# Layer-norm stage: normalisation moved to the Scalar engine, modulation folded into the norm's gain and offset, and the residual stream rebuilt partly on GpSimd

A Trainium2 kernel in raw Bass, reviewed for correctness before it was run.

## The reference

~~~python
import math
import jax, jax.numpy as jnp
from jax import lax
import numpy as np
D_MODEL = 1024
BATCH = 1
SEQ = 512
DEPTH = 2
N_MIXERS = 2
DILATED_GROUPS = ((128, 1), (512, 4), (2048, 16))
N_DIL_GROUPS = len(DILATED_GROUPS)
A_HEADS = 16
A_HEAD_DIM = D_MODEL // A_HEADS
ATTN_BLOCK = 128
ROPE_THETA = 10000.0
GDN_HEADS = 8
GDN_HEAD_DIM = D_MODEL // GDN_HEADS
GDN_WIDTH = GDN_HEADS * GDN_HEAD_DIM
CONV_WIDTH = 4
GDN_CHUNK = 64
N_EXPERTS = 64
TOP_K = 8
N_EXPERT_GROUPS = 8
TOPK_GROUPS = 4
EXPERT_DIM = 256
SHARED_DIM = 256
ROUTED_SCALE = 2.5
MOE_BLOCK = 128
ALPHA = (2 * DEPTH) ** 0.25
BETA = (8 * DEPTH) ** -0.25
LN_EPS = 1e-5
RMS_EPS = 1e-6
kernel_name = "hybrid_dilated_attn_gdn_moe_deepnorm"
def layer_norm(x, g, b):
    xf = x.astype(jnp.float32)
    mu = jnp.mean(xf, -1, keepdims=True)
    var = jnp.mean(jnp.square(xf - mu), -1, keepdims=True)
    return ((xf - mu) * lax.rsqrt(var + LN_EPS) * g + b).astype(x.dtype)
def modulate(x, c, w_ada, b_ada):
    shift, scale, gate = jnp.split(c @ w_ada + b_ada, 3, axis=-1)
    h = x * (1.0 + scale[:, None, :]) + shift[:, None, :]
    return h, 1.0 + gate[:, None, :]
def deepnorm_residual(x, y, gate, g, b):
    return layer_norm(ALPHA * x + gate * y, g, b)
def rotary(t, positions):
    half = t.shape[-1] // 2
    inv_freq = ROPE_THETA ** (-jnp.arange(half, dtype=jnp.float32) / half)
    ang = positions.astype(jnp.float32)[..., None] * inv_freq
    cos = jnp.cos(ang)[:, :, None, :]
    sin = jnp.sin(ang)[:, :, None, :]
    t1 = t[..., :half].astype(jnp.float32)
    t2 = t[..., half:].astype(jnp.float32)
    return jnp.concatenate([t1 * cos - t2 * sin, t2 * cos + t1 * sin], axis=-1)
def dilated_window_attention(q, k, v, window, dil):
    B, H, S, hd = q.shape
    steps = window // dil
    assert steps <= ATTN_BLOCK
    span = dil * ATTN_BLOCK
    Sp = -(-S // span) * span
    L = Sp // dil
    nb = L // ATTN_BLOCK
    pad = ((0, 0), (0, 0), (0, Sp - S), (0, 0))
    def by_residue(t):
        return jnp.pad(t, pad).reshape(B, H, L, dil, hd).transpose(0, 1, 3, 2, 4)
    def kv_blocks(t):
        t = jnp.pad(by_residue(t), ((0, 0), (0, 0), (0, 0), (ATTN_BLOCK, 0), (0, 0)))
        t = t.reshape(B, H, dil, nb + 1, ATTN_BLOCK, hd)
        return jnp.concatenate([t[:, :, :, :-1], t[:, :, :, 1:]], axis=-2)
    qb = by_residue(q).reshape(B, H, dil, nb, ATTN_BLOCK, hd)
    kb = kv_blocks(k)
    vb = kv_blocks(v)
    s = jnp.einsum('bhrnqd,bhrnkd->bhrnqk', qb, kb)
    qi = jnp.arange(ATTN_BLOCK)[:, None]
    kj = jnp.arange(2 * ATTN_BLOCK)[None, :]
    dist = qi + ATTN_BLOCK - kj
    band = (dist >= 0) & (dist <= steps)
    before_start = (jnp.arange(nb)[:, None, None] == 0) & (kj[None] < ATTN_BLOCK)
    valid = band[None] & ~before_start
    s = jnp.where(valid, s, -jnp.inf)
    m = jnp.max(s, axis=-1, keepdims=True)
    p = jnp.exp(s - m)
    l = jnp.sum(p, axis=-1, keepdims=True)
    o = jnp.einsum('bhrnqk,bhrnkd->bhrnqd', p, vb) / l
    lse = (m + jnp.log(l))[..., 0]
    o = o.reshape(B, H, dil, L, hd).transpose(0, 1, 3, 2, 4).reshape(B, H, Sp, hd)[:, :, :S]
    lse = lse.reshape(B, H, dil, L).transpose(0, 1, 3, 2).reshape(B, H, Sp)[:, :, :S]
    return o, lse
def dilated_attention_mixer(h, positions, w_in, w_out):
    B, S, D = h.shape
    proj = (h @ w_in).reshape(B, S, N_DIL_GROUPS, 3, A_HEADS, A_HEAD_DIM)
    scale = A_HEAD_DIM ** -0.5
    outs, lses = [], []
    for gi, (window, dil) in enumerate(DILATED_GROUPS):
        q = (rotary(proj[:, :, gi, 0], positions) * scale).transpose(0, 2, 1, 3)
        k = rotary(proj[:, :, gi, 1], positions).transpose(0, 2, 1, 3)
        v = proj[:, :, gi, 2].astype(jnp.float32).transpose(0, 2, 1, 3)
        o, lse = dilated_window_attention(q, k, v, window, dil)
        outs.append(o)
        lses.append(lse)
    wts = jax.nn.softmax(jnp.stack(lses), axis=0)
    o = jnp.sum(wts[..., None] * jnp.stack(outs), axis=0)
    o = o.transpose(0, 2, 1, 3).reshape(B, S, A_HEADS * A_HEAD_DIM).astype(h.dtype)
    return o @ w_out
def causal_depthwise_conv(x, w):
    K = w.shape[0]
    S = x.shape[1]
    xp = jnp.pad(x, ((0, 0), (K - 1, 0), (0, 0)))
    y = xp[:, 0:S] * w[0]
    for j in range(1, K):
        y = y + xp[:, j:j + S] * w[j]
    return y
def l2_normalize(t):
    return t * lax.rsqrt(jnp.sum(jnp.square(t), -1, keepdims=True) + RMS_EPS)
def gated_delta_rule(q, k, v, g, beta):
    B, S, H, dk = q.shape
    dv = v.shape[-1]
    C = GDN_CHUNK
    N = S // C
    def chunks(t):
        t = jnp.moveaxis(t.astype(jnp.float32), 2, 1)
        return t.reshape((B, H, N, C) + t.shape[3:])
    q, k, v, g, beta = chunks(q), chunks(k), chunks(v), chunks(g), chunks(beta)
    gc = jnp.cumsum(g, axis=-1)
    causal = jnp.tril(jnp.ones((C, C), bool))
    strict = jnp.tril(jnp.ones((C, C), bool), -1)
    decay = jnp.exp(jnp.where(causal, gc[..., :, None] - gc[..., None, :], -jnp.inf))
    kb = k * beta[..., None]
    lower = jnp.where(strict, jnp.einsum('bhnid,bhnjd->bhnij', kb, k) * decay, 0.0)
    a_mat = lower + jnp.eye(C, dtype=jnp.float32)
    rhs = jnp.concatenate([v * beta[..., None], kb * jnp.exp(gc)[..., None]], axis=-1)
    sol = lax.linalg.triangular_solve(a_mat, rhs, left_side=True, lower=True,
                                      unit_diagonal=True)
    u, w = sol[..., :dv], sol[..., dv:]
    qk = jnp.einsum('bhnid,bhnjd->bhnij', q, k) * decay
    qg = q * jnp.exp(gc)[..., None]
    kdec = k * jnp.exp(gc[..., -1:] - gc)[..., None]
    glast = jnp.exp(gc[..., -1])
    def step(state, xs):
        u_n, w_n, qk_n, qg_n, kdec_n, gl_n = xs
        v_new = u_n - jnp.einsum('bhcd,bhde->bhce', w_n, state)
        o = (jnp.einsum('bhcd,bhde->bhce', qg_n, state)
             + jnp.einsum('bhij,bhje->bhie', qk_n, v_new))
        state = state * gl_n[..., None, None] + jnp.einsum('bhcd,bhce->bhde', kdec_n, v_new)
        return state, o
    xs = tuple(jnp.moveaxis(t, 2, 0) for t in (u, w, qk, qg, kdec, glast))
    _, o = lax.scan(step, jnp.zeros((B, H, dk, dv), jnp.float32), xs)
    return o.transpose(1, 0, 3, 2, 4).reshape(B, S, H, dv)
def gated_deltanet_mixer(h, w_in, conv_w, a_log, dt_bias, norm_w, w_out):
    B, S, D = h.shape
    H, dh, W = GDN_HEADS, GDN_HEAD_DIM, GDN_WIDTH
    proj = h @ w_in
    qkv = jax.nn.silu(causal_depthwise_conv(proj[..., :3 * W], conv_w))
    z = proj[..., 3 * W:4 * W].astype(jnp.float32).reshape(B, S, H, dh)
    a = proj[..., 4 * W:4 * W + H].astype(jnp.float32)
    b = proj[..., 4 * W + H:].astype(jnp.float32)
    qkv = qkv.astype(jnp.float32).reshape(B, S, 3, H, dh)
    q = l2_normalize(qkv[:, :, 0]) * dh ** -0.5
    k = l2_normalize(qkv[:, :, 1])
    v = qkv[:, :, 2]
    beta = jax.nn.sigmoid(b)
    g = -jnp.exp(a_log.astype(jnp.float32)) * jax.nn.softplus(a + dt_bias)
    o = gated_delta_rule(q, k, v, g, beta)
    o = o * lax.rsqrt(jnp.mean(jnp.square(o), -1, keepdims=True) + RMS_EPS) * norm_w
    o = o * jax.nn.silu(z)
    return o.reshape(B, S, W).astype(h.dtype) @ w_out
def swiglu(x, w1, w3, w2):
    return (jax.nn.silu(x @ w1) * (x @ w3)) @ w2
def moe(h, router_w, router_bias, w1, w3, w2, ws1, ws3, ws2):
    B, S, D = h.shape
    T = B * S
    xt = h.reshape(T, D)
    scores = jax.nn.sigmoid((xt @ router_w).astype(jnp.float32))
    biased = scores + router_bias.astype(jnp.float32)
    grp = biased.reshape(T, N_EXPERT_GROUPS, N_EXPERTS // N_EXPERT_GROUPS)
    gscore = jnp.sum(lax.top_k(grp, 2)[0], axis=-1)
    _, gidx = lax.top_k(gscore, TOPK_GROUPS)
    gmask = jnp.any(gidx[..., :, None] == jnp.arange(N_EXPERT_GROUPS), axis=-2)
    emask = jnp.repeat(gmask, N_EXPERTS // N_EXPERT_GROUPS, axis=-1)
    _, eidx = lax.top_k(jnp.where(emask, biased, -jnp.inf), TOP_K)
    gates = jnp.take_along_axis(scores, eidx, axis=-1)
    gates = gates / jnp.sum(gates, -1, keepdims=True) * ROUTED_SCALE
    n_assign = T * TOP_K
    flat_e = eidx.reshape(-1)
    flat_tok = jnp.repeat(jnp.arange(T, dtype=jnp.int32), TOP_K)
    flat_w = gates.reshape(-1)
    order = jnp.argsort(flat_e)
    se, stok, sw = flat_e[order], flat_tok[order], flat_w[order]
    counts = jnp.bincount(flat_e, length=N_EXPERTS)
    start = jnp.cumsum(counts) - counts
    padded = (counts + MOE_BLOCK - 1) // MOE_BLOCK * MOE_BLOCK
    pend = jnp.cumsum(padded)
    pstart = pend - padded
    dest = pstart[se] + jnp.arange(n_assign) - start[se]
    n_blocks = -(-n_assign // MOE_BLOCK) + N_EXPERTS
    P = n_blocks * MOE_BLOCK
    row_tok = jnp.full((P,), T, jnp.int32).at[dest].set(stok)
    row_w = jnp.zeros((P,), jnp.float32).at[dest].set(sw)
    blk_e = jnp.minimum(jnp.searchsorted(pend, jnp.arange(n_blocks) * MOE_BLOCK, side='right'),
                        N_EXPERTS - 1)
    x_pad = jnp.concatenate([xt, jnp.zeros((1, D), xt.dtype)], axis=0)
    def expert_block(acc, blk):
        tok, wt, e = blk
        y = swiglu(x_pad[tok], w1[e], w3[e], w2[e])
        return acc.at[tok].add(y * wt[:, None].astype(y.dtype)), None
    acc, _ = lax.scan(expert_block, jnp.zeros((T + 1, D), xt.dtype),
                      (row_tok.reshape(n_blocks, MOE_BLOCK),
                       row_w.reshape(n_blocks, MOE_BLOCK), blk_e))
    out = acc[:T] + swiglu(xt, ws1, ws3, ws2)
    return out.reshape(B, S, D)
def setup_inputs(seed: int = 0) -> dict:
    key = jax.random.key(seed)
    ks = jax.random.split(key, 24)
    D = D_MODEL
    n_a = (DEPTH + 1) // 2
    n_b = DEPTH // 2
    H = GDN_HEADS
    def nrm(k, shape, s):
        return jax.random.normal(k, shape, jnp.float32) * s
    x = nrm(ks[0], (BATCH, SEQ, D), 1.0)
    c = nrm(ks[1], (BATCH, D), 1.0)
    positions = jnp.broadcast_to(jnp.arange(SEQ, dtype=jnp.int32), (BATCH, SEQ))
    ada_w = nrm(ks[2], (DEPTH, 2, D, 3 * D), 0.1 * D ** -0.5)
    ada_b = nrm(ks[3], (DEPTH, 2, 3 * D), 0.02)
    ln_g = 1.0 + nrm(ks[4], (DEPTH, 2, D), 0.02)
    ln_b = nrm(ks[5], (DEPTH, 2, D), 0.02)
    attn_w_in = nrm(ks[6], (n_a, D, N_DIL_GROUPS * 3 * A_HEADS * A_HEAD_DIM), D ** -0.5)
    attn_w_out = nrm(ks[7], (n_a, A_HEADS * A_HEAD_DIM, D), BETA * (A_HEADS * A_HEAD_DIM) ** -0.5)
    gdn_w_in = nrm(ks[8], (n_b, D, 4 * GDN_WIDTH + 2 * H), D ** -0.5)
    gdn_conv_w = nrm(ks[9], (n_b, CONV_WIDTH, 3 * GDN_WIDTH), CONV_WIDTH ** -0.5)
    gdn_a_log = jnp.log(jax.random.uniform(ks[10], (n_b, H), jnp.float32, 1.0, 16.0))
    dt = jnp.exp(jax.random.uniform(ks[11], (n_b, H), jnp.float32,
                                    math.log(1e-3), math.log(1e-1)))
    gdn_dt_bias = jnp.log(jnp.expm1(dt))
    gdn_norm_w = 1.0 + nrm(ks[12], (n_b, GDN_HEAD_DIM), 0.02)
    gdn_w_out = nrm(ks[13], (n_b, GDN_WIDTH, D), BETA * GDN_WIDTH ** -0.5)
    router_w = nrm(ks[14], (DEPTH, D, N_EXPERTS), D ** -0.5)
    router_bias = nrm(ks[15], (DEPTH, N_EXPERTS), 0.01)
    expert_w1 = nrm(ks[16], (DEPTH, N_EXPERTS, D, EXPERT_DIM), D ** -0.5)
    expert_w3 = nrm(ks[17], (DEPTH, N_EXPERTS, D, EXPERT_DIM), D ** -0.5)
    expert_w2 = nrm(ks[18], (DEPTH, N_EXPERTS, EXPERT_DIM, D), BETA * EXPERT_DIM ** -0.5)
    shared_w1 = nrm(ks[19], (DEPTH, D, SHARED_DIM), D ** -0.5)
    shared_w3 = nrm(ks[20], (DEPTH, D, SHARED_DIM), D ** -0.5)
    shared_w2 = nrm(ks[21], (DEPTH, SHARED_DIM, D), BETA * SHARED_DIM ** -0.5)
    return {"x": x, "c": c, "positions": positions, "ada_w": ada_w, "ada_b": ada_b,
            "ln_g": ln_g, "ln_b": ln_b, "attn_w_in": attn_w_in, "attn_w_out": attn_w_out,
            "gdn_w_in": gdn_w_in, "gdn_conv_w": gdn_conv_w, "gdn_a_log": gdn_a_log,
            "gdn_dt_bias": gdn_dt_bias, "gdn_norm_w": gdn_norm_w, "gdn_w_out": gdn_w_out,
            "router_w": router_w, "router_bias": router_bias, "expert_w1": expert_w1,
            "expert_w3": expert_w3, "expert_w2": expert_w2, "shared_w1": shared_w1,
            "shared_w3": shared_w3, "shared_w2": shared_w2}
def reference(x, c, positions, ada_w, ada_b, ln_g, ln_b, attn_w_in, attn_w_out,
              gdn_w_in, gdn_conv_w, gdn_a_log, gdn_dt_bias, gdn_norm_w, gdn_w_out,
              router_w, router_bias, expert_w1, expert_w3, expert_w2,
              shared_w1, shared_w3, shared_w2):
    for i in range(DEPTH):
        j = i // N_MIXERS
        h, gate = modulate(x, c, ada_w[i, 0], ada_b[i, 0])
        if i % N_MIXERS == 0:
            y = dilated_attention_mixer(h, positions, attn_w_in[j], attn_w_out[j])
        else:
            y = gated_deltanet_mixer(h, gdn_w_in[j], gdn_conv_w[j], gdn_a_log[j],
                                     gdn_dt_bias[j], gdn_norm_w[j], gdn_w_out[j])
        x = deepnorm_residual(x, y, gate, ln_g[i, 0], ln_b[i, 0])
        h, gate = modulate(x, c, ada_w[i, 1], ada_b[i, 1])
        y = moe(h, router_w[i], router_bias[i], expert_w1[i], expert_w3[i], expert_w2[i],
                shared_w1[i], shared_w3[i], shared_w2[i])
        x = deepnorm_residual(x, y, gate, ln_g[i, 1], ln_b[i, 1])
    return x
_drawn_inputs = setup_inputs
def setup_inputs(seed=0):
    import zlib
    import numpy as np
    out = dict(_drawn_inputs(seed))
    spreads = {}
    factors = {'gdn_norm_w': 3.587}
    for name, (base, spread) in spreads.items():
        noise = np.random.default_rng([zlib.crc32(name.encode()), seed]).standard_normal(out[name].shape)
        drawn = base * np.exp(spread * noise) if base else spread * noise
        out[name] = __import__('jax').numpy.asarray(drawn.astype(out[name].dtype))
    for name, factor in factors.items():
        out[name] = (out[name] * factor).astype(out[name].dtype)
    return out
~~~

## The kernel before

This version passed the check below.

Parts that the change does not touch are left out, as marked.

~~~python
from contextlib import ExitStack
import numpy as np
import concourse.bass as bass
from concourse import mybir
F32 = mybir.dt.float32
BF16 = mybir.dt.bfloat16
I32 = mybir.dt.int32
U32 = mybir.dt.uint32
ALU = mybir.AluOpType
ACT = mybir.ActivationFunctionType
AX = mybir.AxisListType
P = 128
SEQ, D = 512, 1024
TT = SEQ // P
KT = D // P
DEPTH = 2
ALPHA = (2 * DEPTH) ** 0.25
LN_EPS, RMS_EPS = 1e-5, 1e-6
NEG = -1e30
HEADS, HD = 16, 64
GROUPS = 3
WINDOW0 = 128
QUADS = HEADS // 4
QF = 4 * HD
RES = 4
ROPE_THETA = 10000.0
GH, GD = 8, 128
CONV = 4
NE, TOPK, NG, TOPG = 64, 8, 8, 4
ED = 256
CAP = P
OVB = SEQ * TOPK // (CAP + 1)
ROUTED_SCALE = 2.5
class Stage:
    def __init__(self, nc, tag):
        self.nc, self.tag, self.ctx, self.sems = nc, tag, ExitStack(), []
    def sb(self, name, shape, dt=F32):
        return self.ctx.enter_context(self.nc.sbuf_tensor(f"{self.tag}_{name}", shape, dt))
    def ps(self, name, shape, dt=F32):
        return self.ctx.enter_context(self.nc.psum_tensor(f"{self.tag}_{name}", shape, dt))
    def sem(self, name):
        s = self.ctx.enter_context(self.nc.semaphore(f"{self.tag}_{name}"))
        self.sems.append(s)
        return s
    def close(self, gathers=False):
        if gathers:
            self.nc.gpsimd.dma_reset()
        for s in self.sems:
            self.nc.gpsimd.sem_clear(s)
        self.nc.all_engine_barrier()
        self.ctx.close()
# ... lines 52 to 62 left out
def alloc_core(nc, ctx):
    c = Core()
    def sb(name, shape, dt=F32):
        return ctx.enter_context(nc.sbuf_tensor(f"core_{name}", shape, dt))
# ... lines 67 to 74 left out
def setup_stage(nc, c, A):
    st = Stage(nc, "setup")
    loaded, filled, selected = st.sem("loaded"), st.sem("filled"), st.sem("selected")
    with nc.Block() as block:
# ... lines 79 to 83 left out
        def _(dve):
# ... lines 85 to 87 left out
            dve.wait_ge(loaded, 32)
        @block.gpsimd
        def _(pool):
            pool.wait_ge(filled, 3)
# ... lines 92 to 97 left out
class AdaRows:
    TURNS = 4
    QA = 3 * D // TURNS
    def __init__(self, nc, c, st, A, mods, rows, slots):
# ... lines 102 to 107 left out
        self.w_in = [st.sem(f"ada_w_in{s}") for s in range(slots)]
        (self.asked, self.used, self.summed, self.ready, self.bias_in, self.stored) = [
            st.sem("ada_" + x) for x in "asked used summed ready bias_in stored".split()]
        self.aw = [A["ada_w"][m // 2, m % 2].rearrange("(p k) n -> p k n", k=KT) for m in mods]
        self.bias = A["ada_b"].rearrange("l s n -> (l s) n")
    def load(self, pool, i, j):
        pool.wait_ge(self.used, self.steps * i + j + 1)
# ... lines 115 to 120 left out
    def add(self, dve, i, j):
        m, k, s = j // KT, j % KT, j % self.slots
        dve.wait_ge(self.w_in[s], 16 * (self.steps // self.slots) * i + 16 * (j // self.slots + 1))
        if k == 0:
            dve.wait_ge(self.summed, self.n * i + m + 1)
            ins = self.nc.vector.tensor_scalar(self.acc[:, m], self.w[:, s], self.c.c[:, k:k + 1], None, ALU.mult)
        else:
            dve.wait_ge(self.used, self.steps * i + j + self.slots)
            ins = self.nc.vector.scalar_tensor_tensor(out=self.acc[:, m], in0=self.w[:, s], scalar=self.c.c[:, k:k + 1],
                                                      in1=self.acc[:, m], op0=ALU.mult, op1=ALU.add)
        ins.then_inc(self.used, 1)
    def total(self, pe, i, m, outs):
        half = self.QA // 2
        pe.wait_ge(self.used, self.steps * i + KT * (m + 1) + self.slots)
        for n, out in enumerate(outs):
            last = self.nc.tensor.matmul(out, self.c.ones[:], self.acc[:, m, n * half:(n + 1) * half], start=True, stop=True)
        last.then_inc(self.summed, 1)
    def finish(self, dve, i, m, outs):
        half = self.QA // 2
        dve.wait_ge(self.bias_in, 16 * i + 16)
        dve.wait_ge(self.summed, self.n * i + m + 1 + self.n)
        for n, out in enumerate(outs):
            r = self.row[:, m, n * half:(n + 1) * half]
            self.nc.vector.tensor_tensor(r, out[0:1], r, ALU.add).then_inc(self.ready, 1)
    def cols(self, t, i):
        return t[self.first:self.first + self.n, bass.ds(i * self.QA, self.QA)].rearrange("(a m) n -> a m n", a=1)
    def load_bias(self, sp, i):
        sp.wait_ge(self.stored, 16 * i + 16)
        sp.sem_inc(self.asked, 1)
        sp.dma_start(self.row[:], self.cols(self.bias, i)).then_inc(self.bias_in, 16)
    def store(self, sp, i):
        sp.wait_ge(self.ready, 2 * self.n * i + 2 * self.n)
        sp.sem_inc(self.asked, 1)
        sp.dma_start(self.cols(self.rows, i), self.row[:]).then_inc(self.stored, 16)
def norm_stage(nc, c, A, norm, mod, ada_rows=None, h_rows=None, out=None, weights=None):
    direct = mod is not None and ada_rows is None
    st = Stage(nc, f"norm{norm}")
    SLOTS = 2
    sem = st.sem
    rows_in, x_out, h_out = sem("rows_in"), sem("x_out"), sem("h_out")
    bias_in = sem("bias_in")
    w_in = [sem(f"w_in{i}") for i in range(SLOTS)]
    spread = sem("spread")
    w_used, ada_sum, ada_ready = sem("w_used"), sem("ada_sum"), sem("ada_ready")
    dve_step, var_ready, std_ready = sem("dve_step"), sem("var_ready"), sem("std_ready")
    x_ready, h_ready, turned, laid = sem("x_ready"), sem("h_ready"), sem("turned"), sem("laid")
    if norm is not None:
        g = st.sb("g", [P, D])
        b = st.sb("b", [P, D])
        stats = st.sb("stats", [P, TT, 2, 6])
        mv = st.sb("mv", [P, TT, 2])
        std = st.sb("std", [P, TT])
        eps = st.sb("eps", [P, 1])
        xn = st.sb("xn", [P, 2, D])
    if direct:
        w = st.sb("w", [P, SLOTS, 3 * D])
        bias = st.sb("bias", [P, 3 * D])
        cb = st.sb("cb", [P, KT, P])
        ada_ps = [st.ps(f"ada{n}", [P, 512]) for n in range(6)]
    if mod is not None:
        h = st.sb("h", [P, TT, D])
        tp = [st.ps(f"tp{n}", [P, 4, P]) for n in range(2)]
        aw = A["ada_w"][mod // 2, mod % 2].rearrange("(p k) n -> p k n", k=KT)
    def row(t, i):
        return t[i // 2, i % 2].rearrange("(a n) -> a n", a=1).partition_broadcast(P)
    with nc.Block() as block:
        @block.sync
        def _(sp):
            if weights is not None:
                if norm is not None:
                    sp.wait_ge(rows_in, 32)
                sp.wait_ge(bias_in, 16)
                weights.load_early(sp)
            if direct:
                for k in range(KT):
                    if k >= SLOTS:
                        sp.wait_ge(w_used, k - SLOTS + 1)
                    sp.dma_start(w[:, k % SLOTS], aw[:, k]).then_inc(w_in[k % SLOTS], 16)
            for t in range(TT):
                if h_rows is not None:
                    sp.wait_ge(h_ready, t + 1)
                    sp.dma_start(h_rows[t * P:(t + 1) * P, :], h[:, t]).then_inc(h_out, 16)
                if out is not None:
                    sp.wait_ge(x_ready, t + 1)
                    sp.dma_start(out[0, t * P:(t + 1) * P, :], c.x[:, t]).then_inc(x_out, 16)
            if h_rows is not None:
                sp.wait_ge(h_out, 16 * TT)
            if out is not None:
                sp.wait_ge(x_out, 16 * TT)
        @block.scalar
        def _(act):
            if norm is not None:
                act.dma_start(g[:], row(A["ln_g"], norm)).then_inc(rows_in, 16)
                act.dma_start(b[:], row(A["ln_b"], norm)).then_inc(rows_in, 16)
            if direct:
                act.dma_start(bias[:], row(A["ada_b"], mod)).then_inc(bias_in, 16)
            elif mod is not None:
                act.dma_start(c.ada[:].rearrange("p a n -> p (a n)"),
                              ada_rows[mod].rearrange("(a n) -> a n", a=1).partition_broadcast(P)).then_inc(bias_in, 16)
            if norm is not None:
                for t in range(TT):
                    act.wait_ge(var_ready, t + 1)
                    nc.scalar.activation(std[:, t:t + 1], mv[:, t, 1:2], ACT.Sqrt, bias=eps[:]).then_inc(std_ready, 1)
            if mod is not None:
                for t in range(TT):
                    for q in range(2):
                        act.wait_ge(turned, 2 * t + q + 1)
                        nc.scalar.copy(c.hT[:, 4 * q:4 * q + 4, t * P:(t + 1) * P], tp[q][:]).then_inc(laid, 1)
                act.wait_ge(laid, 2 * TT)
        @block.vector
        def _(dve):
            ch = Chain(dve, dve_step)
            if direct:
                nc.vector.tensor_copy(cb[:], c.c[:].rearrange("p (k o) -> p k o", o=1).broadcast_to([P, KT, P])).then_inc(spread, 1)
            if norm is not None:
                ch.do(nc.vector.memset(eps[:], LN_EPS))
                for t in range(TT):
                    for q in range(2):
                        ch.do(nc.vector.bn_stats(stats[:, t, q], c.x[:, t, q * 512:(q + 1) * 512]))
                ch.sync()
                for t in range(TT):
                    nc.vector.bn_aggr(mv[:, t], stats[:, t]).then_inc(var_ready, 1)
                dve.wait_ge(var_ready, TT)
                dve.wait_ge(std_ready, TT)
                ch.do(nc.vector.reciprocal(std[:], std[:]))
                dve.wait_ge(rows_in, 32)
                ch.sync()
                for t in range(TT):
                    ch.do(nc.vector.tensor_scalar(xn[:, t % 2], c.x[:, t], mv[:, t, 0:1], std[:, t:t + 1],
                                                  ALU.subtract, ALU.mult))
                    ch.sync()
                    ch.do(nc.vector.tensor_tensor(xn[:, t % 2], xn[:, t % 2], g[:], ALU.mult))
                    ch.sync()
                    nc.vector.tensor_tensor(c.x[:, t], xn[:, t % 2], b[:], ALU.add).then_inc(x_ready, 1)
                dve.wait_ge(x_ready, TT)
            if mod is not None:
                dve.wait_ge(bias_in, 16)
                if direct:
                    dve.wait_ge(ada_sum, 1)
                    for n in range(6):
                        nc.vector.tensor_tensor(c.ada[:, n // 2, n % 2 * 512:(n % 2 + 1) * 512], ada_ps[n][:],
                                                bias[:, n * 512:(n + 1) * 512], ALU.add).then_inc(ada_ready, 1)
                    dve.wait_ge(ada_ready, 6)
                for t in range(TT):
                    ch.do(nc.vector.scalar_tensor_tensor(out=h[:, t], in0=c.ada[:, 1], scalar=1.0, in1=c.x[:, t],
                                                         op0=ALU.add, op1=ALU.mult))
                    ch.sync()
                    nc.vector.tensor_tensor(h[:, t], h[:, t], c.ada[:, 0], ALU.add).then_inc(h_ready, 1)
                dve.wait_ge(h_ready, TT)
        @block.tensor
        def _(pe):
            if direct:
                pe.wait_ge(spread, 1)
                for k in range(KT):
                    pe.wait_ge(w_in[k % SLOTS], 16 * (k // SLOTS + 1))
                    for n in range(6):
                        last = nc.tensor.matmul(ada_ps[n][:], cb[:, k], w[:, k % SLOTS, n * 512:(n + 1) * 512],
                                                start=k == 0, stop=k == KT - 1)
                    last.then_inc(w_used if k < KT - 1 else ada_sum, 1)
            if mod is not None:
                for t in range(TT):
                    pe.wait_ge(h_ready, t + 1)
                    for q in range(2):
                        if t:
                            pe.wait_ge(laid, 2 * t - 1 + q)
                        for k in range(4):
                            last = nc.tensor.transpose(tp[q][:, k], h[:, t, 4 * q + k::KT], c.ident[:])
                        last.then_inc(turned, 1)
    st.close()
def attention_stage(nc, c, A, ada_rows):
    st = Stage(nc, "attn")
    SLOTS = 3
    CH = 3 * GROUPS
    NPROJ = 2 * CH
    PC = 2 * SLOTS
    NROT = 4 * GROUPS
    UNITS = 4 * RES
    KEYS = SEQ + 2 * P
    C1, C2 = 6.28125, float(np.float32(0.0019350051879882812))
    C3 = float(2 * np.pi - C1 - C2)
    ROUND = 12582912.0
    w = st.sb("w", [P, SLOTS, KT, QF])
    v = st.sb("v", [P, GROUPS, TT, QF])
    q = st.sb("q", [P, GROUPS, 2, 2, SEQ])
    k = st.sb("k", [P, GROUPS, 2, SEQ])
    raw = st.sb("raw", [P, 2, SEQ])
    swp = st.sb("swp", [P, 2, SEQ])
    rot = st.sb("rot", [P, 2, SEQ])
    cos = st.sb("cos", [P, SEQ])
    sin = st.sb("sin", [P, SEQ])
    mask = st.sb("mask", [P, RES, KEYS])
    sm = st.sb("sm", [P, 2, KEYS])
    prob = st.sb("prob", [P, 2, KEYS])
    probT = st.sb("probT", [P, 2, KEYS])
    o = st.sb("o", [P, 2, P])
    oT = st.sb("oT", [P, KT, SEQ])
    small = st.sb("small", [P, 12])
    top = small[:, 0:2]
    bias = small[:, 2:4]
    den = small[:, 4:8]
    rden = small[:, 8:12]
# ... lines 322 to 338 left out
    oT_done, oT_ready = sem("oT_done"), sem("oT_ready")
    dve_step, pool_step, tables_in, angle_ready = sem("dve_step"), sem("pool_step"), sem("tables_in"), sem("angle_ready")
    sin_ready, diff_ready, parity_ready, mask_ready = sem("sin_ready"), sem("diff_ready"), sem("parity_ready"), sem("mask_ready")
    turn_seen = sem("turn_seen")
    y_done, y_used = sem("y_done"), sem("y_used")
    DVE_T = NROT // 2 + 2 * NROT + UNITS
# ... lines 345 to 353 left out
    with nc.Block() as block:
        @block.sync
        def _(sp):
            sp.sem_inc(ada.stored, 16)
            with sp.Fori(0, QUADS) as i:
                ada.load_bias(sp, i)
                for n, (g, s) in enumerate(chunks):
                    sp.wait_ge(proj_done, NPROJ * i + 2 * n + 2)
                    sp.sem_inc(turn_seen, 1)
                    sp.dma_start(w[:, n % SLOTS], w_dram[:, :, g, s, bass.ds(i * QF, QF)]).then_inc(w_in[n % SLOTS], 16)
                ada.store(sp, i)
            for n in range(4):
                if n < SLOTS:
                    sp.wait_ge(proj_done, NPROJ * QUADS + 2 * n + 2)
                else:
                    sp.wait_ge(y_done, TT * (n - SLOTS + 1))
                sp.dma_start(w[:, n % SLOTS], wo_dram[:, :, n * QF:(n + 1) * QF]).then_inc(w_in[n % SLOTS], 16)
            sp.wait_ge(ada.stored, 16 * QUADS + 16)
        @block.scalar
        def _(act):
# ... lines 374 to 376 left out
            nc.scalar.activation(sin[:], raw[:, 0], ACT.Sin).then_inc(sin_ready, 1)
            nc.scalar.activation(cos[:], raw[:, 1], ACT.Sin, scale=-1.0, bias=halfpi[:]).then_inc(sin_ready, 1)
            act.sem_inc(proj_free, 2)
            act.sem_inc(pT_ready, 1)
            with act.Fori(0, QUADS) as i:
                n = m = 0
                for g, s in chunks:
                    for half_ in range(2):
                        act.wait_ge(proj_done, NPROJ * i + n + 1 + PC)
                        if s == 2:
                            nc.scalar.copy(v[:, g, 2 * half_:2 * half_ + 2, :],
                                           proj[n % 2][:].rearrange("p (t f) -> p t f", f=QF)).then_inc(proj_free, 1)
                        else:
                            act.wait_ge(rot_done, NROT * i + m + 1)
                            nc.scalar.copy(raw[:, m % 2], proj[n % 2][:]).then_inc(proj_free, 1)
# ... lines 392 to 398 left out
                for step in range(UNITS + 1):
# ... lines 400 to 405 left out
                    if u < UNITS:
                        act.wait_ge(bias_ready, UNITS * i + u + 1)
                        act.wait_ge(tp_done, UNITS * i + u + 1)
                        nc.scalar.activation(prob[:, u % 2], sm[:, u % 2], ACT.Exp, bias=bias[:, u % 2:u % 2 + 1],
                                             scale=HD ** -0.5, accum_out=den[:, u % 4:u % 4 + 1]).then_inc(p_ready, 1)
        @block.gpsimd
        def _(pool):
            ch = Chain(pool, pool_step)
            ch.do(pool.iota(diff[:], pattern=[[-1, P]], base=P, channel_multiplier=1))
            ch.do(pool.memset(mask[:, :, 0:SEQ + P], 0.0))
# ... lines 416 to 437 left out
        def _(dve):
# ... lines 439 to 444 left out
            ch.do(nc.vector.memset(halfpi[:], float(np.pi / 2)))
            dve.wait_ge(pool_step, 2)
            ch.do(nc.vector.tensor_single_scalar(diff[:], diff[:], 3, ALU.bitwise_and))
            ch.sync()
# ... lines 449 to 454 left out
            ch.sync()
            ch.do(nc.vector.tensor_scalar(turns, turns, ROUND, None, ALU.subtract))
            ch.sync()
            for part, src in ((C1, ang), (C2, rest), (C3, rest)):
# ... lines 459 to 469 left out
            with dve.Fori(0, QUADS) as i:
                ch = Chain(dve, dve_step, DVE_T * i + first)
                m = 0
                for g in range(GROUPS):
                    for s in range(2):
                        for pair in range(2):
# ... lines 476 to 482 left out
                            if s == 0:
                                for hh in range(2):
# ... lines 485 to 487 left out
                                    if hh == 0:
                                        ch.do(ins)
                            else:
                                to = k[:, g, pair]
                                if g == 0:
                                    ins = nc.vector.tensor_tensor(to, rot[:, 0], rot[:, 1], ALU.add)
                                else:
                                    ins = nc.vector.tensor_tensor(to.rearrange("p (r j) -> p j r", r=RES), a, b, ALU.add)
                            ins.then_inc(rot_done, 1)
# ... lines 497 to 503 left out
                for step in range(UNITS + 4):
                    u = step
                    if u < UNITS:
# ... lines 507 to 515 left out
                        dve.wait_ge(sm_ready, UNITS * i + u + 2)
                        nc.vector.tensor_scalar(bias[:, u % 2:u % 2 + 1], top[:, u % 2:u % 2 + 1], -HD ** -0.5, None,
                                                ALU.mult).then_inc(bias_ready, 1)
                    u = step - 2
# ... lines 520 to 527 left out
                    u = step - 3
                    if u >= 0 and u % 2:
                        pair, r = u // 8, u // 2 % RES
                        dve.wait_ge(oT_done, UNITS // 2 * i + u // 2 + 1)
# ... lines 532 to 547 left out
        def _(pe):
# ... lines 549 to 552 left out
            with pe.Fori(0, QUADS) as i:
                n = 0
                for j, (g, s) in enumerate(chunks):
                    pe.wait_ge(w_in[j % SLOTS], 16 * (CH // SLOTS) * i + 16 * (j // SLOTS + 1))
                    for half_ in range(2):
                        pe.wait_ge(proj_free, NPROJ * i + n + 1)
                        if s == 2:
                            for t in range(2 * half_, 2 * half_ + 2):
                                toks = slice(t * P, (t + 1) * P) if g == 0 else slice(t, SEQ, RES)
                                for kk in range(KT):
                                    last = nc.tensor.matmul(proj[n % 2][:, t % 2 * QF:(t % 2 + 1) * QF],
                                                            c.hT[:, kk, toks], w[:, j % SLOTS, kk], start=kk == 0, stop=kk == KT - 1)
                        else:
                            for kk in range(KT):
                                last = nc.tensor.matmul(proj[n % 2][:], w[:, j % SLOTS, kk, half_ * P:(half_ + 1) * P],
# ... lines 568 to 574 left out
                for step in range(UNITS + 4):
# ... lines 576 to 595 left out
                    if 0 <= u < UNITS:
# ... lines 597 to 601 left out
                        for b in range(6):
                            g, t = (0, b) if b < 4 else (b - 3, r)
                            last = nc.tensor.matmul(pv[:, 0:P], probT[:, u % 2, b * P:(b + 1) * P],
                                                    v[:, g, t, pair * P:(pair + 1) * P], start=b == 0, stop=b == 5)
                        last.then_inc(pv_done, 1)
                    u = step - 3
                    if u >= 0 and u % 2:
                        pe.wait_ge(o_ready, UNITS * i + u + 2)
                        if u > 1:
# ... lines 611 to 624 left out
class ExpertWeights:
    EARLY = 3
# ... lines 627 to 642 left out
    def load_up(self, sp, e, slot, done):
        for a, src in enumerate(self.up_dram):
            sp.dma_start(self.up_slot(slot, a), src[:, bass.ds(e, 1)].rearrange("p a n -> p (a n)")).then_inc(done, 16)
    def load_down(self, sp, e, slot, done):
# ... lines 647 to 655 left out
def moe_stage(nc, c, A, l, h_rows, y_rows, ew):
    st = Stage(nc, f"moe{l}")
    BIG = 1e5
    PICKED = 1e30
# ... lines 660 to 724 left out
    YG = 2
    NYG = 4
# ... lines 727 to 731 left out
    FIRST, LAST = "first", "last"
# ... lines 733 to 748 left out
    def column(t, e, where):
        return t[:, :, bass.ds(e, 1)] if where is None else t[:, :, e:e + 1]
    with nc.Block() as block:
        @block.sync
        def _(sp):
# ... lines 754 to 767 left out
            sp.wait_ge(h_done, NE + 1)
            for a, name in enumerate(("shared_w1", "shared_w3")):
                sp.dma_start(ew.up_slot(2, a), A[name][l].rearrange("(p k) n -> p (k n)", k=KT)).then_inc(sh_in, 16)
            sp.wait_ge(y_done, NE + 1)
# ... lines 772 to 790 left out
        def _(act):
# ... lines 792 to 794 left out
            nc.scalar.activation(sg[:], pi[:, 0:TT * NE].rearrange("p (t e) -> p t e", e=NE), ACT.Sigmoid).then_inc(sg_ready, 1)
            def turned(k, slot):
                act.wait_ge(tx_done, 2 * k + 2)
                nc.scalar.copy(xT[:, slot, 0:4], tx[0][:]).then_inc(xT_act, 1)
# ... lines 799 to 801 left out
            def step(i, u, where):
# ... lines 803 to 805 left out
                if where != LAST or u < 2:
                    turned(e + 2, b)
                if where != LAST or u < 3:
                    silu(e + 1, 1 - b)
# ... lines 810 to 814 left out
            act.sem_inc(y_ready, 1)
            turned(0, 0), silu(0, 0), turned(1, 1)
            for_all_steps(act, step)
            act.wait_ge(y_out[0], 16 * (NE // 2))
# ... lines 819 to 832 left out
            for t in range(TT):
# ... lines 834 to 839 left out
                nc.scalar.copy(hT2[:, t % 2], th[:]).then_inc(sh_hT, 1)
        @block.gpsimd
        def _(pool):
            pool.iota(ii[:], pattern=[[1, P]], base=0, channel_multiplier=0).then_inc(iota_ready, 1)
# ... lines 844 to 892 left out
        def _(dve):
# ... lines 894 to 945 left out
            ch.sync()
            ch.do(nc.vector.tensor_tensor(kth[:], kth[:], self32[:], ALU.subtract))
            ch.sync()
            dve.wait_ge(consts, 4)
# ... lines 950 to 962 left out
            def to_write(s):
                with nc.allow_low_precision(reason="sums of small integers"):
                    return nc.vector.tensor_reduce(yidx[:, s:s + 1], pi[:, 2:5], AX.X, ALU.add)
            def turned(k, slot):
                dve.wait_ge(tx_done, 2 * k + 2)
                nc.vector.tensor_copy(xT[:, slot, 4:8], tx[1][:]).then_inc(xT_dve, 1)
# ... lines 969 to 978 left out
            one_hot(pos[:, :, 3:4], 1).then_inc(hot_ready, 1)
            turned(0, 0), turned(1, 1), product(0, 0)
            def step(i, u, where):
                e, b = 4 * i + u, u % 2
# ... lines 983 to 987 left out
                if where != LAST or u < 2:
                    turned(e + 2, b)
                if where != LAST or u < 3:
                    product(e + 1, 1 - b)
                if where == FIRST:
                    gates(u)
                if where != LAST or u < 1:
                    if where != FIRST or u:
                        dve.wait_ge(y_out[1 - b], 32 * i + 16 * ((u + 1) // 2))
                    to_write((u + 3) % 4).then_inc(idx_ready, 1)
                if where == FIRST and u == 3:
                    further_blocks()
            def gates(t):
# ... lines 1001 to 1011 left out
            def further_blocks():
# ... lines 1013 to 1039 left out
                ch.sync()
                ch.do(nc.vector.tensor_tensor(ovf[:, 1], iota[:, 0:OVB], ovf[:, 1], ALU.subtract))
                ch.sync()
                ch.do(nc.vector.tensor_scalar(ovf[:, 1], ovf[:, 1], float(CAP), float(CAP), ALU.mult, ALU.add))
# ... lines 1044 to 1051 left out
            def block(j):
                e = dve.value_load(ovi[0:1, bass.ds(j, 1)], min_val=0, max_val=NE - 1)
                nc.vector.tensor_scalar(pcol[:], pos[:, :, bass.ds(e, 1)].rearrange("p t a -> p (t a)"),
                                        ovf[:, 1, bass.ds(j, 1)], None, ALU.subtract).then_inc(ov["pcol"], 1)
                dve.wait_ge(ov["pcol"], j + 1)
                one_hot(pcol[:].rearrange("p (t o) -> p t o", o=1), 0).then_inc(ov["hot"], 1)
# ... lines 1058 to 1068 left out
            for t in range(TT):
                a = acc[:, t % 2]
                for k in range(TOPK):
# ... lines 1072 to 1074 left out
                    if k == 0:
                        nc.vector.tensor_scalar(a, src, by, None, ALU.mult).then_inc(yg_used, 1)
                    else:
                        nc.vector.scalar_tensor_tensor(out=a, in0=src, scalar=by, in1=a, op0=ALU.mult, op1=ALU.add).then_inc(yg_used, 1)
                    dve.wait_ge(yg_used, n + 1)
# ... lines 1080 to 1088 left out
        def _(pe):
# ... lines 1090 to 1123 left out
            for tt in range(TT):
                for s in range(tt + 1):
                    nc.tensor.matmul(pr[:, tt * NE:(tt + 1) * NE], before[:] if s == tt else onesb[:], sel[:, s],
                                     start=s == 0, stop=s == tt)
            for s in range(TT):
# ... lines 1129 to 1148 left out
            def step(i, u, where):
                e, b = 4 * i + u, u % 2
                if where != LAST or u < 1:
                    pe.wait_ge(hot_ready, e + 5)
                    pe.wait_ge(idx_ready, 2 * e + 6)
                    at = (lambda t: num[:, t, bass.ds(e + 3, 1)].rearrange("p a n -> p (a n)")) if where is None else \
                        (lambda t: num[:, t, e + 3])
                    rows(1 - b, at, idx_done)
# ... lines 1157 to 1204 left out
def delta_stage(nc, c, A, ada_rows):
    st = Stage(nc, "gdn")
    HP = 2
    TURNS = GH // HP
    PF = HP * GD
    KINDS = 4
    K_, Q_, V_, Z_ = 1, 0, 2, 3
    NCONV = 3 * HP
    W = GH * GD
    TH = TT * GH
    BASE = 16
    LEVELS = (16, 32, 64)
# ... lines 1217 to 1225 left out
    nw = st.sb("nw", [P, 1])
    eps = st.sb("eps", [P, 1])
    dtb = st.sb("dtb", [P, GH])
    alog = st.sb("alog", [P, GH])
    soft = st.sb("soft", [P, 5, TT, GH])
    tab = st.sb("tab", [P, 7, TT, GH])
    G_, NGC, NBEG, KD, BE, NBE, GL = range(7)
# ... lines 1233 to 1239 left out
    S = st.sb("S", [P, HP, 2, P])
# ... lines 1241 to 1248 left out
    BELOW, ABOVE, LINK, CAUSAL = 0, 1, 2, 5
# ... lines 1250 to 1254 left out
    ab_done, ab_copied, ab_turned, conv_turned = sem("ab_done"), sem("ab_copied"), sem("ab_turned"), sem("conv_turned")
    x_ready, act_small, g_ready, gc_done, kd_arg, tab_ready = (sem("x_ready"), sem("act_small"), sem("g_ready"), sem("gc_done"),
                                                               sem("kd_arg"), sem("tab_ready"))
    k_ln, q_ln, o_ln = sem("k_ln"), sem("q_ln"), sem("o_ln")
# ... lines 1259 to 1290 left out
    with nc.Block() as block:
        @block.sync
        def _(sp):
            sp.dma_start(wab[:], w_dram[:, :, 4 * W:4 * W + 2 * GH]).then_inc(abw_in, 16)
            sp.sem_inc(ada.stored, 16)
            with sp.Fori(0, TURNS) as i:
                ada.load_bias(sp, i)
                for n, kind in enumerate(order):
                    sp.wait_ge(proj_done, 2 * KINDS * i + 2 * n + 2)
                    sp.sem_inc(w_asked, 1)
                    sp.dma_start(w[:, n % 2], w_dram[:, :, bass.ds(i * PF + kind * W, PF)]).then_inc(w_in[n % 2], 16)
                ada.store(sp, i)
            for n in range(4):
                if n < 2:
                    sp.wait_ge(proj_done, 2 * KINDS * TURNS + 2 * n + 2)
                else:
                    sp.wait_ge(out_done, TT * (n - 1))
                sp.dma_start(w[:, n % 2], wo_dram[:, :, n * PF:(n + 1) * PF]).then_inc(w_in[n % 2], 16)
            sp.wait_ge(ada.stored, 16 * TURNS + 16)
        @block.scalar
        def _(act):
# ... lines 1312 to 1322 left out
            nc.scalar.activation(alog[:], alog[:], ACT.Exp).then_inc(act_small, 1)
            act.wait_ge(x_ready, 1)
            nc.scalar.activation(soft[:, 1], soft[:, 1], ACT.Exp, scale=-1.0).then_inc(act_small, 1)
            act.wait_ge(x_ready, 2)
            nc.scalar.activation(soft[:, 3], soft[:, 2], ACT.Ln).then_inc(act_small, 1)
            act.wait_ge(gc_done, 1)
# ... lines 1329 to 1335 left out
            with act.Fori(0, TURNS) as i:
# ... lines 1337 to 1345 left out
                for h in range(HP):
                    act.wait_ge(kk_norm, 2 * i + h + 1)
                    nc.scalar.activation(E1[h][:], ps[h][1][:], ACT.Ln, bias=eps[:]).then_inc(k_ln, 1)
                copy_raw(4)
                for h in range(HP):
                    act.wait_ge(q_norm, 2 * i + h + 1)
                    nc.scalar.activation(E0[h][:], ps[h][2][:], ACT.Ln, bias=eps[:]).then_inc(q_ln, 1)
                for h in range(HP):
                    act.wait_ge(k_ln, 2 * i + h + 1)
                    nc.scalar.activation(E1[h][:], E1[h][:], ACT.Exp, scale=-0.5).then_inc(k_rs, 1)
                for h in range(HP):
                    act.wait_ge(q_ln, 2 * i + h + 1)
                    nc.scalar.activation(E0[h][:], E0[h][:], ACT.Exp, scale=-0.5).then_inc(q_rs, 1)
                for h in range(HP):
                    n = 2 * i + h + 1
                    act.wait_ge(masked, n)
                    nc.scalar.activation(qg[h][:], ps[h][0][:], ACT.Exp).then_inc(eg_row, 1)
                    for t in range(TT):
                        last = nc.scalar.activation(dT[h][:, t], P1[h][:, t], ACT.Exp, bias=cur[:, NGC, t, h:h + 1])
                    last.then_inc(dT_ready, 1)
                silu(4, vT[0]), copy_raw(5), silu(5, vT[1])
                for h in range(HP):
                    act.wait_ge(proj_done, 2 * KINDS * i + 6 + h + 5)
                    nc.scalar.activation(flat(zs[h]), pj[h][:], ACT.Silu).then_inc(proj_free, 1)
                for s, (pd, qd) in enumerate(((P1, Q1), (P0, Q0), (P1, None))):
                    for h in range(HP):
                        act.wait_ge(pw_done[s], 2 * i + h + 1)
                        if s == 1:
                            act.wait_ge(E_first, 2 * i + h + 1)
                        last = nc.scalar.copy(pd[h][:], ps[h][1][:])
                        if qd is not None:
                            last = nc.scalar.copy(qd[h][:], ps[h][2][:])
                        last.then_inc(pw_ready[s], 1)
# ... lines 1379 to 1391 left out
                for h in range(HP):
                    act.wait_ge(o_done, 2 * i + h + 1)
                    nc.scalar.activation(P1[h][:], ps[h][0][:], ACT.Square, scale=GD ** -0.5).then_inc(o_sq, 1)
                for h in range(HP):
                    act.wait_ge(o_norm, 2 * i + h + 1)
                    nc.scalar.activation(Q1[h][:], ps[h][1][:], ACT.Ln, bias=eps[:]).then_inc(o_ln, 1)
                for h in range(HP):
                    act.wait_ge(o_ln, 2 * i + h + 1)
                    nc.scalar.activation(Q1[h][:], Q1[h][:], ACT.Exp, scale=-0.5).then_inc(o_rs, 1)
        @block.gpsimd
        def _(pool):
            pool.wait_ge(tab_ready, 1)
            with pool.Fori(0, TURNS) as i:
# ... lines 1405 to 1422 left out
                for j in range(2, 6):
                    ada.load(pool, i, j)
                for s, dst in enumerate((P0, P1, P0)):
                    for h in range(HP):
                        pool.wait_ge((e_done[1], e_done[2], y_done_[0])[s], 2 * i + h + 1)
# ... lines 1428 to 1433 left out
        def _(dve):
# ... lines 1435 to 1438 left out
            ch.do(nc.vector.memset(raw[:, :, 0:CONV - 1], 0.0))
            ch.do(nc.vector.memset(eps[:], RMS_EPS))
            dve.wait_ge(small_in, 64)
            dve.wait_ge(conv_turned, 1)
# ... lines 1443 to 1447 left out
            ch.sync()
            nc.vector.scalar_tensor_tensor(out=e, in0=x, scalar=-1.0, in1=x, op0=ALU.mult, op1=ALU.max).then_inc(x_ready, 1)
            dve.wait_ge(act_small, 3)
            nc.vector.tensor_scalar(u, e, 1.0, None, ALU.add).then_inc(x_ready, 1)
            dve.wait_ge(x_ready, 2)
            ch.do(nc.vector.tensor_scalar(fix, u, -1.0, None, ALU.add))
            ch.sync()
            ch.do(nc.vector.tensor_tensor(fix, e, fix, ALU.subtract))
            dve.wait_ge(act_small, 4)
            ch.do(nc.vector.reciprocal(u, u))
# ... lines 1458 to 1478 left out
            with dve.Fori(0, TURNS) as i:
                def conv(m, kind):
                    dve.wait_ge(proj_free, 2 * KINDS * i + m + 3)
                    dve.wait_ge(silu_ready, NCONV * i + m + 1)
                    for j in range(CONV):
                        src, to = raw[:, m % 2, j:j + SEQ], acc[:, m % 2]
                        wj = cw[:, j, kind, m % 2:m % 2 + 1]
                        if j == 0:
                            last = nc.vector.tensor_scalar(to, src, wj, None, ALU.mult)
                        else:
                            last = nc.vector.scalar_tensor_tensor(out=to, in0=src, scalar=wj, in1=to, op0=ALU.mult, op1=ALU.add)
                        if j < CONV - 1:
# ... lines 1491 to 1532 left out
                for s in range(6):
                    src, dst = (E0, E1) if s % 2 == 0 else (E1, E0)
                    for h in range(HP):
                        dve.wait_ge(e_done[s], 2 * i + h + 1)
                        dve.wait_ge(E_first if s == 0 else e_ready[s - 1], 2 * i + h + 1)
                        nc.vector.tensor_tensor(dst[h][:], ps[h][0][:], src[h][:], ALU.add).then_inc(e_ready[s], 1)
                    if s < 4:
# ... lines 1540 to 1573 left out
        def _(pe):
# ... lines 1575 to 1591 left out
            NW = CONV * 3 * GH
# ... lines 1593 to 1720 left out
def build(nc, A, out):
    h_rows = nc.dram_tensor("h_rows", (SEQ, D), F32).ap()
    y_rows = nc.dram_tensor("y_rows", (SEQ * TOPK, D), F32).ap()
    ada_rows = nc.dram_tensor("ada_rows", (2 * DEPTH, 3 * D), F32).ap()
# ... lines 1725 to 1738 left out
_INS = ("x", "c", "positions", "ada_w", "ada_b", "ln_g", "ln_b", "attn_w_in", "attn_w_out", "gdn_w_in", "gdn_conv_w",
        "gdn_a_log", "gdn_dt_bias", "gdn_norm_w", "gdn_w_out", "router_w", "router_bias", "expert_w1", "expert_w3",
        "expert_w2", "shared_w1", "shared_w3", "shared_w2")
def kernel(**inputs):
# ... lines 1743 to 1746 left out
    for name in _INS:
        a = np.ascontiguousarray(inputs[name])
        arrays[f"in_{name}_dram"] = a
        A[name] = nc.dram_tensor(f"in_{name}_dram", a.shape, mybir.dt.from_np(a.dtype), kind="ExternalInput").ap()
    out = nc.dram_tensor("out_dram", (1, SEQ, D), F32, kind="ExternalOutput").ap()
# ... lines 1752 to 1755 left out
~~~

## The change

The change shortens the Vector engine's part of each norm stage. ScalarE computes the normalised rows as `x*std + less` with per-partition scale and bias, and VectorE folds the norm's gain and offset with the modulation into `gh` and `bh`, so `h` comes straight from `xn`. Where a modulation follows, the new `c.x` is then built off the critical path, three of the four row tiles on GpSimd; in the last norm GpSimd builds one of four. One `x_ready` semaphore per tile keeps the two producing engines apart.

~~~diff
--- before.py
+++ after.py
@@ -162,17 +162,23 @@
     w_in = [sem(f"w_in{i}") for i in range(SLOTS)]
     spread = sem("spread")
     w_used, ada_sum, ada_ready = sem("w_used"), sem("ada_sum"), sem("ada_ready")
     dve_step, var_ready, std_ready = sem("dve_step"), sem("var_ready"), sem("std_ready")
-    x_ready, h_ready, turned, laid = sem("x_ready"), sem("h_ready"), sem("turned"), sem("laid")
+    h_ready, turned, laid = sem("h_ready"), sem("turned"), sem("laid")
+    less_ready, xn_ready, pool_step = sem("less_ready"), sem("xn_ready"), sem("pool_step")
+    x_ready = [sem(f"x_ready{t}") for t in range(TT)]
     if norm is not None:
         g = st.sb("g", [P, D])
         b = st.sb("b", [P, D])
+        gh = st.sb("gh", [P, D])
+        bh = st.sb("bh", [P, D])
         stats = st.sb("stats", [P, TT, 2, 6])
         mv = st.sb("mv", [P, TT, 2])
         std = st.sb("std", [P, TT])
+        less = st.sb("less", [P, TT])
         eps = st.sb("eps", [P, 1])
-        xn = st.sb("xn", [P, 2, D])
+        xn = st.sb("xn", [P, TT, D])
+        on_pool = (0, 1, 2) if mod is not None else (1,)
     if direct:
         w = st.sb("w", [P, SLOTS, 3 * D])
         bias = st.sb("bias", [P, 3 * D])
         cb = st.sb("cb", [P, KT, P])
@@ -200,9 +206,9 @@
                 if h_rows is not None:
                     sp.wait_ge(h_ready, t + 1)
                     sp.dma_start(h_rows[t * P:(t + 1) * P, :], h[:, t]).then_inc(h_out, 16)
                 if out is not None:
-                    sp.wait_ge(x_ready, t + 1)
+                    sp.wait_ge(x_ready[t], 1)
                     sp.dma_start(out[0, t * P:(t + 1) * P, :], c.x[:, t]).then_inc(x_out, 16)
             if h_rows is not None:
                 sp.wait_ge(h_out, 16 * TT)
             if out is not None:
@@ -217,11 +223,14 @@
             elif mod is not None:
                 act.dma_start(c.ada[:].rearrange("p a n -> p (a n)"),
                               ada_rows[mod].rearrange("(a n) -> a n", a=1).partition_broadcast(P)).then_inc(bias_in, 16)
             if norm is not None:
+                act.wait_ge(var_ready, TT)
+                nc.scalar.activation(std[:], mv[:, :, 1], ACT.Sqrt, bias=eps[:]).then_inc(std_ready, 1)
+                act.wait_ge(less_ready, 1)
                 for t in range(TT):
-                    act.wait_ge(var_ready, t + 1)
-                    nc.scalar.activation(std[:, t:t + 1], mv[:, t, 1:2], ACT.Sqrt, bias=eps[:]).then_inc(std_ready, 1)
+                    nc.scalar.activation(xn[:, t], c.x[:, t], ACT.Identity, scale=std[:, t:t + 1], bias=less[:, t:t + 1])\
+                        .then_inc(xn_ready, 1)
             if mod is not None:
                 for t in range(TT):
                     for q in range(2):
                         act.wait_ge(turned, 2 * t + q + 1)
@@ -239,35 +248,61 @@
                         ch.do(nc.vector.bn_stats(stats[:, t, q], c.x[:, t, q * 512:(q + 1) * 512]))
                 ch.sync()
                 for t in range(TT):
                     nc.vector.bn_aggr(mv[:, t], stats[:, t]).then_inc(var_ready, 1)
-                dve.wait_ge(var_ready, TT)
-                dve.wait_ge(std_ready, TT)
+                dve.wait_ge(std_ready, 1)
                 ch.do(nc.vector.reciprocal(std[:], std[:]))
+                ch.sync()
+                nc.vector.scalar_tensor_tensor(out=less[:], in0=mv[:, :, 0], scalar=-1.0, in1=std[:], op0=ALU.mult,
+                                               op1=ALU.mult).then_inc(less_ready, 1)
                 dve.wait_ge(rows_in, 32)
-                ch.sync()
-                for t in range(TT):
-                    ch.do(nc.vector.tensor_scalar(xn[:, t % 2], c.x[:, t], mv[:, t, 0:1], std[:, t:t + 1],
-                                                  ALU.subtract, ALU.mult))
-                    ch.sync()
-                    ch.do(nc.vector.tensor_tensor(xn[:, t % 2], xn[:, t % 2], g[:], ALU.mult))
-                    ch.sync()
-                    nc.vector.tensor_tensor(c.x[:, t], xn[:, t % 2], b[:], ALU.add).then_inc(x_ready, 1)
-                dve.wait_ge(x_ready, TT)
             if mod is not None:
                 dve.wait_ge(bias_in, 16)
-                if direct:
-                    dve.wait_ge(ada_sum, 1)
-                    for n in range(6):
-                        nc.vector.tensor_tensor(c.ada[:, n // 2, n % 2 * 512:(n % 2 + 1) * 512], ada_ps[n][:],
-                                                bias[:, n * 512:(n + 1) * 512], ALU.add).then_inc(ada_ready, 1)
-                    dve.wait_ge(ada_ready, 6)
+            if norm is not None and mod is not None:
+                ch.do(nc.vector.scalar_tensor_tensor(out=gh[:], in0=c.ada[:, 1], scalar=1.0, in1=g[:], op0=ALU.add, op1=ALU.mult))
+                ch.do(nc.vector.scalar_tensor_tensor(out=bh[:], in0=c.ada[:, 1], scalar=1.0, in1=b[:], op0=ALU.add, op1=ALU.mult))
+                ch.sync()
+                ch.do(nc.vector.tensor_tensor(bh[:], bh[:], c.ada[:, 0], ALU.add))
+                ch.sync()
+                for t in range(TT):
+                    dve.wait_ge(xn_ready, t + 1)
+                    ch.do(nc.vector.tensor_tensor(h[:, t], xn[:, t], gh[:], ALU.mult))
+                    ch.sync()
+                    nc.vector.tensor_tensor(h[:, t], h[:, t], bh[:], ALU.add).then_inc(h_ready, 1)
+            elif mod is not None:
+                dve.wait_ge(ada_sum, 1)
+                for n in range(6):
+                    nc.vector.tensor_tensor(c.ada[:, n // 2, n % 2 * 512:(n % 2 + 1) * 512], ada_ps[n][:],
+                                            bias[:, n * 512:(n + 1) * 512], ALU.add).then_inc(ada_ready, 1)
+                dve.wait_ge(ada_ready, 6)
                 for t in range(TT):
                     ch.do(nc.vector.scalar_tensor_tensor(out=h[:, t], in0=c.ada[:, 1], scalar=1.0, in1=c.x[:, t],
                                                          op0=ALU.add, op1=ALU.mult))
                     ch.sync()
                     nc.vector.tensor_tensor(h[:, t], h[:, t], c.ada[:, 0], ALU.add).then_inc(h_ready, 1)
+            if norm is not None:
+                for t in range(TT):
+                    if t not in on_pool:
+                        dve.wait_ge(xn_ready, t + 1)
+                        ch.do(nc.vector.tensor_tensor(xn[:, t], xn[:, t], g[:], ALU.mult))
+                        ch.sync()
+                        nc.vector.tensor_tensor(c.x[:, t], xn[:, t], b[:], ALU.add).then_inc(x_ready[t], 1)
+                        dve.wait_ge(x_ready[t], 1)
+            if mod is not None:
                 dve.wait_ge(h_ready, TT)
+        if norm is not None:
+            @block.gpsimd
+            def _(pool):
+                pool.wait_ge(rows_in, 32)
+                for n, t in enumerate(on_pool):
+                    pool.wait_ge(xn_ready, t + 1)
+                    if mod is not None:
+                        pool.wait_ge(h_ready, t + 1)
+                    pool.tensor_tensor(xn[:, t], xn[:, t], g[:], ALU.mult).then_inc(pool_step, 1)
+                    pool.wait_ge(pool_step, n + 1)
+                    pool.tensor_tensor(c.x[:, t], xn[:, t], b[:], ALU.add).then_inc(x_ready[t], 1)
+                for t in on_pool:
+                    pool.wait_ge(x_ready[t], 1)
         @block.tensor
         def _(pe):
             if direct:
                 pe.wait_ge(spread, 1)
~~~

## The check

The check is the build for the chip, then a run in the instruction-level simulator with its race detector on. The run must end, and the outputs must be finite and agree with the reference within bounds. The ways it can end:

A. it passes
B. a data race: two accesses to the same memory (SBUF, PSUM or DRAM) that nothing orders, a PSUM bank conflict among them
C. a semaphore race: a wait that different increments can meet, or an increment or clear that is not ordered with a wait and can change what the wait sees
D. deadlock or hang: instructions wait on each other for ever, whether the build finds the cycle, the simulator stops, or the run times out
E. NaN or inf turns up in an output or on the way
F. wrong values: finite, but they differ from the reference by more than the check allows
G. a read of memory that was never written or still holds another tile's data, or an access out of bounds
H. the build refuses the kernel: no space, an operand or instruction that the hardware rules do not allow, or a check of the builder such as low-precision accumulation
I. the chip stops the program with an error

## The review, before the run

**Algebra.** `gh = (1+scale)*g` and `bh = (1+scale)*b + shift`. So `xn*gh + bh` equals `(xn*g + b)*(1+scale) + shift`, the reference `modulate` of the normed x. `less = -mean*rstd`, and Identity of `x*std + less` is `(x-mean)*rstd`. Only rounding changes.

**std, mv, eps.** The `eps` memset and the `bn_stats` are followed by `ch.sync()` before `bn_aggr`. ScalarE waits `var_ready, TT`, does one Sqrt over [P, 4] and increments `std_ready` once, and VectorE waits for 1. The dropped `dve.wait_ge(var_ready, TT)` is implied through ScalarE, so reading `mv[:, :, 0]` for `less` is ordered. The reciprocal is followed by `ch.sync()`, and `less_ready` then covers both `std` and `less` for ScalarE.

**xn.** It now has TT slots, so no tile is reused between t values. ScalarE writes tile t, and `xn_ready` reaches t+1 in ScalarE's order. VectorE waits t+1 before it reads. GpSimd overwrites `xn[:, t]` in place, a hazard against VectorE's `h` multiply. Its `pool.wait_ge(h_ready, t + 1)` is met by the second `h` op, which is issued after `ch.sync()` on the first, so that read is over. For tile 3 VectorE does both steps itself, with the same sync in between.

**c.x.** Its readers are `bn_stats` and the Identity pass; in the last norm the output DMA also reads the rebuilt value. The `bn_stats` are synced before `less_ready`, and the Identity pass on tile t is covered by `xn_ready`. Both writers wait for that, so the in-place rebuild is ordered. `h` no longer reads `c.x` when a norm is present.

**GpSimd chain.** `pool_step` reaches n+1 before the add reads `xn`. The Trainium skill's GPSIMD Engine Reference warns that consecutive Pool instructions are no barrier between cores; this wait closes that point. Operands are all SBUF fp32. `g` and `b` are covered by `rows_in, 32`.

**Semaphore counts.** With a modulation, `on_pool` is (0,1,2): GpSimd increments and waits `x_ready[0..2]`, and VectorE increments and waits `x_ready[3]`. In the last norm GpSimd has tile 1 and VectorE has 0, 2 and 3. SP waits each at 1. No semaphore has two incrementing engines. Final increments of `xn_ready`, `pool_step`, `less_ready` and `h_ready` are all waited for before the stage clears them.

**Deadlock.** ScalarE issues its DMAs first, then runs Sqrt and the Identities, which need only `less_ready`. VectorE produces that before waiting on `rows_in`, `bias_in` or `xn_ready`. The `hT` copies come after all Identities, and the transposes need only `h_ready` and earlier `laid`. GpSimd feeds nothing back into this chain. There is no cycle.

**Branches.** The `elif mod is not None` arm waits on `ada_sum`, so it needs the direct path whenever `norm` is None. The combined arm needs `ada_rows`. The first stage is the only one that must compute its own row; the attention and delta stages store the later ones. The calls in `build` are not shown, so this is inferred.

**Space.** `gh`, `bh` and the larger `xn` add 16 KiB per partition. Norm tensors are then about 48 KiB. The core holds about 46 KiB and the expert weights about 82 KiB, for a total near 176 KiB. The Trainium skill's SBUF page gives about 208 KiB usable. The hidden allocation could be somewhat larger and still fit.

**Operands.** Identity takes [P, 1] fp32 scale and bias. `mv[:, :, 1]` is a plain stride-2 view matching [P, 4].

**Numerics.** The new rounding, near 1e-7 relative, could flip a near-tie in expert selection, but the earlier matmul rounding already carries that risk.

The least trusted place is the in-place `xn` update shared by VectorE and GpSimd. The `h_ready` wait closes it.

Chances: A 88%, B 3%, C 1%, D 1%, E 1%, F 2%, G 1%, H 3%, I 0%.

Forecast: A.

## The result

The version passed the check.

## Which parts matter

Each of these was run through the same check:

- the change without its part at lines 221 to 223 (from `for t in range(TT):`) of the kernel before: read memory that it had not written, or went out of bounds ("RuntimeError: Attempt to read data for sbuf tensor norm0_std (id: 50) accessed memory that's potentially conflicting with /   - attn_mask (line 38, ")

## Why

**The `std` handoff, which a run decides.** The kernel before issued four Sqrt instructions, one column each, and VectorE waited `dve.wait_ge(std_ready, TT)` before `nc.vector.reciprocal(std[:], std[:])`. The new ScalarE code waits `act.wait_ge(var_ready, TT)` and issues one Sqrt over all of `std[:]`, with one increment. VectorE now waits `dve.wait_ge(std_ready, 1)`. The wait is right only because that one increment covers four columns.

The run without the part at lines 221 to 223 keeps the old column loop beside the new wait. A count of 1 then means that only the first column is known to be written, while the reciprocal reads all four. The run stopped at `norm0_std`, whose bytes were still counted as `attn_mask`'s, which fits this account.

That same omission also removes every increment of `xn_ready`. The waits on it could never be met, but the run ended earlier, so the hang is not run.

**`mv` without its own wait.** `less` reads `mv[:, :, 0]`, and the change drops `dve.wait_ge(var_ready, TT)`. The order survives because ScalarE waits for all of `var_ready` before the Sqrt whose increment VectorE awaits. If ScalarE waited for fewer than TT, the `std_ready` wait would no longer order this read behind the last `bn_aggr` (not run).

**In-place `xn`.** On tiles 0 to 2 of a norm with a modulation, VectorE reads `xn[:, t]` for `h` and GpSimd then overwrites it. `pool.wait_ge(h_ready, t + 1)` orders them: the increment sits on the second `h` instruction, which follows `ch.sync()` on the multiply that reads `xn`. Without that wait, the multiply by `g` could change `xn` under VectorE's read (not run). Tile 3 stays on VectorE.

**Four slots of `xn`.** ScalarE runs through its four Identity passes with no wait on any reader of `xn`. That is safe because the buffer is `[P, TT, D]`. With the old two slots and `t % 2`, tile 2 could replace tile 0 while still in use (not run).

**`c.x`.** ScalarE reads the old `c.x[:, t]` before either engine rewrites it, and both writers wait `xn_ready` at t+1. In the last norm there is no `h_ready` wait, so this one carries the order alone. The modulation no longer reads `c.x` when a norm is present, so the rebuild can come late.

**One `x_ready` per tile.** Two engines now finish tiles in no fixed order. In the last norm a shared count of 1 could come from GpSimd's tile 1 while SP wants tile 0 (not run). `x_ready[t]` has one producer per tile, and SP, where it stores the output, waits on exactly that one.

**GpSimd's two steps.** `pool.wait_ge(pool_step, n + 1)` separates the multiply from the add that reads its result.

**No cycle.** `less_ready` is produced before VectorE waits on rows, bias or `xn_ready`. ScalarE finishes all Identities before its `turned` waits, and nothing in the stage that feeds `h` waits on GpSimd.

**Numbers.** `less` is minus mean times reciprocal deviation, and `xn*gh + bh` expands to the modulated norm. The rounding differs from the old order, and the check accepted it.

The evidence does not settle which of the other waits the check would catch if missing, nor how much margin remains in space or tolerance. The `Chain` class and the calls in `build` are left out above.

## On a chip

The pass does not show whether moving work to GpSimd saves time: the SBUF page of the Trainium skill says a VectorE instruction with two SBUF inputs contends with a GpSimd instruction that reads SBUF, and here both engines run `tensor_tensor` on SBUF operands in the same stage. How the changed rounding falls on near-ties in the expert selection on a chip is also open; for that point nothing is shown beyond the code.

## The review in hindsight

The forecast was right. The step that a run bears on was the paired count: ScalarE "does one Sqrt over [P, 4] and increments `std_ready` once, and VectorE waits for 1". The run with that part left out failed at `norm0_std`, so this was a load-bearing place.

The review also followed the dropped `var_ready` wait to its replacement through ScalarE. It closed the in-place update of `xn` by noting that `h_ready` comes from the second instruction, after the sync on the first.

It ranked the `xn` update as least trusted, while the only run shown with a part left out tested the `std` handoff. That is no flaw, since no run without the `h_ready` wait is shown. The space estimate and the branch pairing rested on lines left out, and the review marked the branch pairing as inferred.

## What to carry to other kernels

When several small instructions are merged into one wide one, change the producer's increments and the consumer's wait together. A wait of 1 beside a leftover per-column loop lets the consumer read columns not yet written, as the run with that part left out shows. When elementwise work moves to GpSimd, check for a semaphore wait between dependent Pool instructions, as `pool_step` gives here; program order alone does not hold the cores together where one reads partitions that another wrote.
